# A change to a kernel

A Trainium2 kernel in raw Bass. Each change is traced through the code before it is run; then its result is given, and at the end why.

## The inputs

From the reference program:

~~~python
D_MODEL = 1024
BATCH = 1
SEQ = 1024
DEPTH = 1
HEAD_DIM = 64
N_HEADS = 8
N_KV_HEADS = 2
GQA_GROUP = N_HEADS // N_KV_HEADS
ATTN_WIDTH = N_HEADS * HEAD_DIM
KV_WIDTH = N_KV_HEADS * HEAD_DIM
POOL_WIDTH = D_MODEL // 2
POOL_WINDOWS = (2, 4, 8, 16)
N_POOL_GROUPS = len(POOL_WINDOWS)
POOL_GROUP_DIM = POOL_WIDTH // N_POOL_GROUPS
MAX_POOL_WINDOW = max(POOL_WINDOWS)
IN_WIDTH = ATTN_WIDTH + 2 * KV_WIDTH + POOL_WIDTH
MIX_WIDTH = ATTN_WIDTH + POOL_WIDTH
WINDOW = 128
BLOCK = 128
ROT_DIM = HEAD_DIM // 4
ROPE_THETA = 500000.0
D_FF = 4 * D_MODEL
N_MOD = 6
EPS = 1e-6
MAX_START = 1024
kernel_name = "hybrid_swa_sink_pool_adaln_block"
_drawn_inputs = setup_inputs
def setup_inputs(seed: int = 0) -> dict:
    key = jax.random.key(seed)
    ks = jax.random.split(key, 20)
    f32 = jnp.float32
    nrm = lambda k, shape, s: jax.random.normal(k, shape, f32) * s
    x = nrm(ks[0], (BATCH, SEQ, D_MODEL), 1.0)
    c = nrm(ks[1], (BATCH, D_MODEL), 1.0)
    start = jax.random.randint(ks[2], (BATCH, 1), 0, MAX_START, dtype=jnp.int32)
    positions = (start + jnp.arange(SEQ, dtype=jnp.int32)[None, :]).astype(jnp.int32)
    return {
        "x": x,
        "c": c,
        "positions": positions,
        "w_ada": nrm(ks[3], (DEPTH, D_MODEL, N_MOD * D_MODEL), 0.5 * D_MODEL ** -0.5),
        "b_ada": nrm(ks[4], (DEPTH, N_MOD * D_MODEL), 0.01),
        "norm1_g": 1.0 + nrm(ks[5], (DEPTH, D_MODEL), 0.05),
        "w_in": nrm(ks[6], (DEPTH, D_MODEL, IN_WIDTH), D_MODEL ** -0.5),
        "q_norm_g": 1.0 + nrm(ks[7], (DEPTH, HEAD_DIM), 0.05),
        "k_norm_g": 1.0 + nrm(ks[8], (DEPTH, HEAD_DIM), 0.05),
        "attn_sinks": nrm(ks[9], (DEPTH, N_HEADS), 0.5),
        "pool_w": nrm(ks[10], (DEPTH, N_POOL_GROUPS, POOL_GROUP_DIM, POOL_GROUP_DIM), POOL_GROUP_DIM ** -0.5),
        "pool_scale": 1.0 + nrm(ks[11], (DEPTH, POOL_WIDTH), 0.1),
        "w_o": nrm(ks[12], (DEPTH, MIX_WIDTH, D_MODEL), MIX_WIDTH ** -0.5),
        "norm2_g": 1.0 + nrm(ks[13], (DEPTH, D_MODEL), 0.05),
        "w_mlp_in": nrm(ks[14], (DEPTH, D_MODEL, D_FF), D_MODEL ** -0.5),
        "w_mlp_out": nrm(ks[15], (DEPTH, D_FF, D_MODEL), D_FF ** -0.5),
    }
def setup_inputs(seed=0):
    import zlib
    import numpy as np
    out = dict(_drawn_inputs(seed))
    spreads = {}
    factors = {'b_ada': 3.505,
     'norm1_g': 5.162,
     'q_norm_g': 8.0,
     'k_norm_g': 8.0,
     'attn_sinks': 200.0,
     'pool_scale': 2.726,
     'norm2_g': 7.256}
    for name, (base, spread) in spreads.items():
        noise = np.random.default_rng([zlib.crc32(name.encode()), seed]).standard_normal(out[name].shape)
        drawn = base * np.exp(spread * noise) if base else spread * noise
        out[name] = __import__('jax').numpy.asarray(drawn.astype(out[name].dtype))
    for name, factor in factors.items():
        out[name] = (out[name] * factor).astype(out[name].dtype)
    return out
~~~

## The kernel

This version passes the check below. Parts that the changes do not touch are left out, as marked.

~~~python
from contextlib import ExitStack
import concourse.bass as bass
import numpy as np
from concourse import mybir
P = 128
F32 = mybir.dt.float32
F32R = mybir.dt.float32r
BF16 = mybir.dt.bfloat16
I32 = mybir.dt.int32
ALU = mybir.AluOpType
ACT = mybir.ActivationFunctionType
AX_X = mybir.AxisListType.X
HEAD_DIM = 64
# ... lines 14 to 22 left out
SH1, SC1, G1, SH2, SC2, G2 = range(6)
# ... lines 24 to 33 left out
def build(nc, x, c, positions, w_ada, b_ada, norm1_g, w_in, q_norm_g, k_norm_g, attn_sinks,
          pool_w, pool_scale, w_o, norm2_g, w_mlp_in, w_mlp_out, out):
    S, D = x.shape[1], x.shape[2]
    IN = w_in.shape[2]
    FF = w_mlp_in.shape[2]
    NH = attn_sinks.shape[1]
    PW = pool_scale.shape[1]
    AW = NH * HEAD_DIM
    KVW = (IN - AW - PW) // 2
# ... lines 43 to 46 left out
    KD = D // P
    NBLK = FF // FB
    NK = KD // 2
# ... lines 50 to 52 left out
    QKV = AW + 2 * KVW
# ... lines 54 to 57 left out
    wada = w_ada[0].rearrange("(p k) n -> p k n", k=KD)
# ... lines 59 to 62 left out
    with ExitStack() as ctx:
        def sem(name):
            return ctx.enter_context(nc.semaphore(name))
        def sb(name, shape, dt=F32):
            return ctx.enter_context(nc.sbuf_tensor(name, shape, dt))
        KB = 1024
        def over(name, shape, at, dt=F32):
            with ExitStack() as hold:
                if at:
                    hold.enter_context(nc.sbuf_tensor(name + "_below", [P, at // 4], F32))
                return hold.enter_context(nc.sbuf_tensor(name, shape, dt))
        ident = sb("ident", [P, P])
        ones = sb("ones", [P, P])
        small = sb("small", [P, 256])
        cols = sb("cols", [P, 72])
        a1, b1, a2, b2 = (small[:, 8 * j:8 * j + 8] for j in range(4))
        silu = small[:, 32:40]
# ... lines 80 to 96 left out
        AT_SLOTS, AT_RAW, AT_ACC, AT_R, AT_H, AT_TOP = 0, 32 * KB, 48 * KB, 52 * KB, 132 * KB, 196 * KB
        slots = over("slots", [P, NT, D], AT_SLOTS)
        raw = over("raw", [P, RING, 1024], AT_RAW)
        acc = over("acc", [P, D], AT_ACC)
        with ExitStack() as mix_ctx:
            mix_ctx.enter_context(nc.sbuf_tensor("below_mix", [P, AT_R // 4], F32))
            def mb(name, shape, dt=F32):
                return mix_ctx.enter_context(nc.sbuf_tensor(name, shape, dt))
# ... lines 105 to 117 left out
            usb = mb("u_rows", [P, 2, PW])
# ... lines 119 to 142 left out
        TL = over("t_sums_lo", [P, 3, NK, HS], AT_SLOTS, F32R)
        TH = over("t_sums_hi", [P, 3, NK, HS], AT_R + 36 * KB, F32R)
# ... lines 145 to 160 left out
        act_scr = nc.dram_tensor("act_scratch", [7, NBLK, P, HS], F32, kind="Internal").ap()
        x2_scr = nc.dram_tensor("x2_scratch", [NT, P, D], F32, kind="Internal").ap()
        psum = ctx.enter_context(nc.psum_tensor("psum", [P, 8, 512], F32))
        windows = psum[:, 1:3, 0:2 * BAND].rearrange("p b (g s) -> p b g s", s=BAND)
        def bank(j):
# ... lines 166 to 175 stand in the diff
            stream += [(job, k) for k in range(KD)]
        stream += [("wo", k) for k in range(KD)]
        stream += [("x", k) for k in range(KD)]
        stream += [("w1", 0), ("w1", 1), ("w1", 2), ("w1", 3)]
        place = {piece: n for n, piece in enumerate(stream)}
        assert EARLY % WIDE == RING and (len(stream) - EARLY) % RING == 0
# ... lines 182 to 187 stand in the diff
        def buffer_of(n):
            if n < EARLY:
# ... lines 190 to 196 left out
        c_in, rows_in, params_in = sem("c_in"), sem("rows_in"), sem("params_in")
        x_in = [sem("x_in0"), sem("x_in1")]
        ident_made = sem("ident_made")
        rows_turned = sem("rows_turned")
        cols_ready = sem("cols_ready")
# ... lines 202 to 206 left out
        posf_ready = sem("posf_ready")
        mask_ready = sem("mask_ready")
        mod_summed = sem("mod_summed")
# ... lines 210 to 216 stand in the diff
        wqkv_hi, wqkv_lo = sem("wqkv_hi"), sem("wqkv_lo")
        wo_hi = sem("wo_hi")
# ... lines 219 to 221 left out
        h_half, h_hi, h_lo = [sem("h_half0"), sem("h_half1")], sem("h_hi"), sem("h_lo")
        u_done, u_kept = sem("u_done"), sem("u_kept")
        band_done, pooled_kept, pout_done, pout_kept = sem("band_done"), sem("pooled_kept"), sem("pout_done"), sem("pout_kept")
        carry_added, carry_kept = sem("carry_added"), sem("carry_kept")
        q_done, kv_done = sem("q_done"), sem("kv_done")
# ... lines 227 to 257 left out
        block = ctx.enter_context(nc.Block())
        def hT(t):
# ... lines 260 to 265 stand in the diff
            return bank(7) if kv == 0 and i < NT - 2 else bank(0)
        def p_blocks(i, kv, blk=None):
# ... lines 268 to 273 left out
        HEAD = 2
# ... lines 275 to 279 left out
        HEAD_QUAD = {"C11": "A11", "C21": "A12", "C12": "S1", "C22": "A22"}
# ... lines 281 to 284 left out
        DOWN = ("P1", "P6", "P2", "P7", "P5", "P4", "P3")
# ... lines 286 to 334 left out
        def raw2_landed(eng, n):
            loads = sum(1 + len(W2_LOADS[step_name(m)]) for m in range(n % RAWS2, n + 1, RAWS2))
            eng.wait_ge(raw2_in[n % RAWS2], 16 * loads)
        def w2_summed_by(eng, n):
            if step_name(n) in ("P6", "P5", "P4", "P3"):
                eng.wait_ge(w2_summed, sum(step_name(m) in ("P6", "P5", "P4", "P3") for m in range(n + 1)))
        POOL_STEPS = (0, 2, 4)
        def op2_made(eng, n):
            if n in POOL_STEPS:
                eng.wait_ge(op2_lo_pool, POOL_STEPS.index(n) + 1)
            else:
                eng.wait_ge(op2_lo_dve, n + 1 - sum(m < n for m in POOL_STEPS))
        class Chain:
            def __init__(self, eng, s, base=0):
                self.eng, self.s, self.n, self.base = eng, s, 0, base
            def step(self, ins):
                ins.then_inc(self.s, 1)
                self.n += 1
            def wait(self):
                self.eng.wait_ge(self.s, self.base + self.n)
        def x2_part(i):
            return 0 if i < 4 else 1 if i < 7 else 2
        def landed(eng, piece):
            n = place[piece]
            buf, use, _ = buffer_of(n)
            eng.wait_ge(raw_in[buf], 16 * use)
            return piece_at(n)
        def wo_lo_made(eng, k):
            if k in WO_DVE:
                eng.wait_ge(wo_lo_dve, WO_DVE.index(k) + 1)
            else:
                eng.wait_ge(wo_lo_pool, WO_POOL.index(k) + 1)
        def freed(eng, n):
            before = buffer_of(n)[2]
            if before < 0:
# ... lines 370 to 376 stand in the diff
                eng.wait_ge(x2_ready, k + 1)
            elif kind == "wo":
                wo_lo_made(eng, k)
            else:
                eng.wait_ge({"wu": wu_lo, "wqkv": wqkv_lo}[kind], k + 1)
        def source(kind, k):
            if kind == "wu":
                return win[:, 2 * k:2 * k + 2, QKV:IN]
            if kind == "wqkv":
                return win[:, k, 0:QKV]
            if kind == "wo":
                return wo[:, k, :]
            if kind == "x":
                return x_rows[k * P:(k + 1) * P, :]
# ... lines 391 to 399 stand in the diff
            if kind == "w1":
                return a.rearrange("p (k n) -> p k n", k=4)
            return a
        rows = pr[:, 0, :, :].rearrange("p h n -> p (h n)")[:, 0:P]
        posi = pr[:, 1, :, :].rearrange("p h n -> p (h n)")[:, 0:P].bitcast(I32)
        scale_row = pr[:, 1, :, :].rearrange("p h n -> p (h n)")[:, 512:1024]
        cin = small[:, 192:200]
        acc_sc = squares[:, :]
# ... lines 408 to 410 left out
        def _(sp):
            def load(n):
                kind, k = stream[n]
                freed(sp, n)
# ... lines 415 to 427 stand in the diff
            sp.dma_start(scale_row, pool_scale.to_broadcast([P, PW])).then_inc(params_in, 16)
            sp.dma_start(poolw[:, :, :], pool_w[0].rearrange("g c d -> c g d")).then_inc(params_in, 16)
# ... lines 430 to 440 left out
            for n in range(place[("wo", 0)], len(stream)):
                kind, k = stream[n]
                if (kind, k) == ("wo", 4):
                    sp.wait_ge(kv_done, NT)
                    sp.dma_start(g1b[:, :], b_ada[:, G1 * D:G1 * D + D].to_broadcast([P, D])).then_inc(g1_in, 16)
# ... lines 446 to 459 left out
            def load_g2(k):
# ... lines 461 to 464 left out
                if k == KD:
                    sp.dma_start(g2in[:, :], b_ada[:, G2 * D:G2 * D + D].to_broadcast([P, D])).then_inc(g2_in, 16)
                else:
                    sp.dma_start(g2in[:, :], source("g2", k)).then_inc(g2_in, 16)
            def store_head(b, quad):
                c_ = {q: c for c, q in HEAD_QUAD.items()}
# ... lines 471 to 557 left out
            for j in range(4):
                sp.wait_ge(y_mixed, Y_COUNT["Y12", j])
                sp.dma_start(out_rows[j * P:(j + 1) * P, HS:D], yU[:, j, :]).then_inc(out_quad[2], 16)
# ... lines 561 to 564 left out
        def _(act):
            act.wait_ge(c_in, 16)
            nc.scalar.activation(ctmp, cin, ACT.Exp, scale=-1.0).then_inc(exp_c, 1)
            act.dma_start(rows[0:48, :], b_ada[0].rearrange("(j p) -> j p", p=P)).then_inc(rows_in, 16)
            act.dma_start(rows[48:56, :], norm1_g[0].rearrange("(j p) -> j p", p=P)).then_inc(rows_in, 16)
            act.dma_start(rows[56:64, :], norm2_g[0].rearrange("(j p) -> j p", p=P)).then_inc(rows_in, 16)
            act.dma_start(posi[64:72, :], positions[0].rearrange("(j p) -> j p", p=P)).then_inc(rows_in, 16)
            def square_x(t):
                act.wait_ge(x_in[t % 2], 16 * (t // 2 + 1))
                if t >= 1:
                    act.wait_ge(x_squared, t)
                if t >= 4:
                    act.wait_ge(qk_sums, t - 1)
                nc.scalar.activation(junk if t < 4 else junk_late, xh[:, t % 2, :], ACT.Square,
                                     accum_out=ssx[:, t:t + 1]).then_inc(x_squared, 1)
            def scale_x(t):
# ... lines 581 to 594 stand in the diff
                elif t == 2:
                    act.wait_ge(kv_done, 1)
                act.wait_ge(h_half[h], t + 1)
                nc.scalar.copy(hT(t)[0][:, 4 * h:4 * h + 4, :], xh[:, t % 2, 512 * h:512 * h + 512]
                               .rearrange("p (k n) -> p k n", n=P)).then_inc(h_hi, 1)
            def hi_wu(j):
                a = landed(act, ("wu", j))
                nc.scalar.copy(wih[:, 2 * j:2 * j + 2, QKV:IN], a.rearrange("p (k n) -> p k n", k=2)).then_inc(wu_hi, 1)
            def hi_wqkv(k):
                a = landed(act, ("wqkv", k))
                nc.scalar.copy(wih[:, k, 0:QKV], a[:, 0:QKV]).then_inc(wqkv_hi, 1)
            square_x(0)
            square_x(1)
# ... lines 608 to 627 stand in the diff
                    act.wait_ge(pv_done, 2 * i + kv - 1)
                for blk in range(1 if i == 0 else 2):
                    nc.scalar.copy(pTh[:, kv, blk, :, :].rearrange("p h q -> p (h q)"), bank(4 + blk)).then_inc(pT_hi, 1)
# ... lines 631 to 652 left out
            def hi_qk(i):
# ... lines 654 to 660 left out
                nc.scalar.copy(kT[:, :, 0, i % 2, :],
                               psum[:, 2, 0:NKV * P].rearrange("p (g n) -> p g n", g=NKV)).then_inc(qk_hi, 1)
            def keep_pout(i):
                act.wait_ge(pout_done, i + 1)
                nc.scalar.copy(slots[:, i, D - PW:D], bank(7)).then_inc(pout_kept, 1)
            def hi_wo(k):
                a = landed(act, ("wo", k))
                nc.scalar.copy(woh[:, k, :], a).then_inc(wo_hi, 1)
            def hi_mix(i, h):
# ... lines 670 to 675 left out
                nc.scalar.copy(mTh[:, 4 * h:4 * h + 4, :],
                               slots[:, i, 512 * h:512 * h + 512].rearrange("p (k n) -> p k n", n=P)).then_inc(mix_hi, 1)
            def keep_u(t):
# ... lines 679 to 685 stand in the diff
                    act.wait_ge(qk_sums, t)
                nc.scalar.activation(squares[:, 0:AW], bank(6), ACT.Square).then_inc(q_squared, 1)
            def square_kv(t):
                act.wait_ge(kv_done, t + 1)
                if t >= 1:
                    act.wait_ge(qk_sums, t)
                nc.scalar.activation(squares[:, AW:AW + KVW], psum[:, 3, 0:KVW], ACT.Square).then_inc(kv_squared, 1)
            def hi_v(t):
                if t >= 4:
                    act.wait_ge(pv_done, 2 * (t - 2))
                nc.scalar.copy(vv[:, t % 4, :, 0, :],
                               psum[:, 3, KVW:2 * KVW].rearrange("p (g d) -> p g d", g=NKV)).then_inc(v_hi, 1)
            def keep_pooled(t):
                act.wait_ge(band_done, t + 1)
                if t < 2:
                    act.wait_ge(x_squared, t + 3)
                nc.scalar.copy(pooledT[:, :].rearrange("p (b g s) -> p b g s", b=2, s=P),
                               windows[:, :, :, 0:P]).then_inc(pooled_kept, 1)
            def sines():
                act.wait_ge(angles_ready, 1)
                for j, at in ((1, 0), (2, 0), (0, ANG), (3, ANG)):
# ... lines 707 to 720 stand in the diff
            keep_pout(0)
            square_x(3)
# ... lines 723 to 725 left out
            scale_x(3)
            keep_u(2)
# ... lines 728 to 940 left out
            for b in range(HEAD, NBLK):
                last = b + 1 == NBLK
# ... lines 943 to 968 left out
        def _(dve):
            own_d = Chain(dve, own["dve"])
            v = nc.vector
            v.memset(ones[:, :], 1.0).then_inc(ident_made, 1)
            dve.wait_ge(exp_c, 1)
            own_d.step(v.tensor_scalar(ctmp, ctmp, 1.0, None, ALU.add))
            own_d.wait()
            own_d.step(v.reciprocal(ctmp, ctmp))
            own_d.wait()
            own_d.step(v.tensor_tensor(silu, cin, ctmp, ALU.mult))
            own_d.wait()
            def add_piece(target_acc, piece, k, done):
                a = landed(dve, piece)
                if k == 0:
                    v.tensor_scalar(target_acc, a, silu[:, 0:1], None, ALU.mult).then_inc(done, 1)
                else:
                    v.scalar_tensor_tensor(out=target_acc, in0=a, scalar=silu[:, k:k + 1], in1=target_acc,
                                           op0=ALU.mult, op1=ALU.add).then_inc(done, 1)
            def angles():
                a0, a1_, a2_ = (ang[:, j * ANG:(j + 1) * ANG] for j in range(3))
                a3 = ang[:, 3 * ANG:4 * ANG]
                inv = (np.float32(ROPE_THETA) ** (-np.arange(0, ROT_DIM, 2, dtype=np.float32) / np.float32(ROT_DIM)))
                for f in range(HALF):
                    ins = v.tensor_scalar(a0.rearrange("p (t f) -> p t f", f=HALF)[:, :, f], cols[:, 64:72],
                                          float(inv[f]), None, ALU.mult)
                own_d.step(ins)
                own_d.wait()
                own_d.step(v.tensor_scalar(a1_, a0, float(1 / (2 * np.pi)), ROUND_MAGIC, ALU.mult, ALU.add))
                own_d.wait()
                own_d.step(v.tensor_scalar(a2_, a1_, -ROUND_MAGIC, None, ALU.add))
                own_d.wait()
                for part in (TWO_PI_1, TWO_PI_2, TWO_PI_3):
                    own_d.step(v.scalar_tensor_tensor(out=a0, in0=a2_, scalar=-part, in1=a0, op0=ALU.mult, op1=ALU.add))
                    own_d.wait()
                own_d.step(v.tensor_scalar(a0, a0, PI_LIMIT, -PI_LIMIT, ALU.min, ALU.max))
                own_d.wait()
                own_d.step(v.tensor_scalar(a3, a0, -1.0, None, ALU.mult))
                own_d.wait()
# ... lines 1007 to 1050 stand in the diff
                    ins = v.tensor_scalar(xh[:, t % 2, k * P:(k + 1) * P], xT_banks(t)[:, k * P:(k + 1) * P],
# ... lines 1052 to 1058 stand in the diff
            def lo_wu(j):
                a = landed(dve, ("wu", j))
                dve.wait_ge(wu_hi, j + 1)
                v.tensor_tensor(wil[:, 2 * j:2 * j + 2, QKV:IN], a.rearrange("p (k n) -> p k n", k=2),
                                wih[:, 2 * j:2 * j + 2, QKV:IN].bitcast(F32), ALU.subtract).then_inc(wu_lo, 1)
            def lo_wqkv(k):
# ... lines 1065 to 1086 stand in the diff
                    dve.wait_ge(pT_hi, p_blocks(i, kv, blk))
                    v.tensor_tensor(pTl[:, kv, blk, :, :].rearrange("p h q -> p (h q)"), bank(4 + blk),
                                    pTh[:, kv, blk, :, :].rearrange("p h q -> p (h q)").bitcast(F32),
                                    ALU.subtract).then_inc(pT_lo, 1)
            def maxes(i, kv):
# ... lines 1092 to 1104 left out
                own_d.wait()
                own_d.step(v.scalar_tensor_tensor(out=mr[:, g], in0=mx[:, g], scalar=-1.0, in1=rq(i)[:, g],
                                                  op0=ALU.mult, op1=ALU.mult))
                own_d.wait()
                own_d.step(v.tensor_tensor(negm[:, g], mr[:, g], nsink[:, g], ALU.min))
                own_d.wait()
                v.tensor_tensor(earg[:, g], sink[:, g], negm[:, g], ALU.add).then_inc(max_ready, 1)
            def dens(i, kv):
# ... lines 1113 to 1115 left out
                own_d.wait()
# ... lines 1117 to 1137 left out
            def add_carry(t):
                dve.wait_ge(pooled_kept, t + 1)
                c4 = carry[:, :, :].rearrange("p (b g) s -> p b g s", b=2)
                if t >= 1:
                    head = pooledT[:, :].rearrange("p (b g s) -> p b g s", b=2, s=P)[:, :, :, 0:MAX_WINDOW]
                    dve.wait_ge(carry_kept, t)
                    v.tensor_tensor(head, head, c4, ALU.add).then_inc(carry_added, 1)
                    dve.wait_ge(carry_added, t)
                v.tensor_copy(c4, windows[:, :, :, P:BAND]).then_inc(carry_kept, 1)
            def add_job_pieces(pieces):
                for n in pieces:
# ... lines 1149 to 1155 stand in the diff
            def sum_qk(t):
                dve.wait_ge(q_squared, t + 1)
                dve.wait_ge(kv_squared, t + 1)
                v.tensor_reduce(ssq, squares[:, 0:AW + KVW]
                                .rearrange("p (h d) -> p h d", d=HEAD_DIM), AX_X, ALU.add).then_inc(qk_sums, 1)
            def gain_q(t):
# ... lines 1162 to 1164 left out
                v.tensor_tensor(qkn[:, 0:NH, :], bank(6).rearrange("p (h d) -> p h d", d=HEAD_DIM),
                                bcast(gqk[:, 0, :], 1, NH), ALU.mult).then_inc(q_gained, 1)
            def norm_k(t):
# ... lines 1168 to 1175 left out
                v.tensor_tensor(vv[:, t % 4, :, 1, :],
                                psum[:, 3, KVW:2 * KVW].rearrange("p (g d) -> p g d", g=NKV),
                                vv[:, t % 4, :, 0, :].bitcast(F32), ALU.subtract).then_inc(v_lo, 1)
            dve.wait_ge(params_in, 16 * 5)
            own_d.step(v.tensor_scalar(nsink, sink, -1.0, None, ALU.mult))
            v.tensor_tensor(poolw[:, :, :].rearrange("p g d -> p (g d)"),
                            poolw[:, :, :].rearrange("p g d -> p (g d)"), scale_row, ALU.mult).then_inc(poolw_ready, 1)
            own_d.step(v.tensor_scalar(gqk[:, 0, :], gqk[:, 0, :], SCALE, None, ALU.mult))
# ... lines 1184 to 1190 stand in the diff
            add_carry(0)
            lo_h(2, 0)
            lo_h(2, 1)
# ... lines 1194 to 1199 left out
            for t in range(2, NT):
                maxes(t - 2, 0)
# ... lines 1202 to 1210 stand in the diff
                        own_d.step(v.scalar_tensor_tensor(out=a2, in0=a2, scalar=1.0, in1=cols[:, 56:64],
                                                          op0=ALU.add, op1=ALU.mult))
                        own_d.wait()
# ... lines 1214 to 1250 left out
            def make_x2(i):
                dve.wait_ge(wo_used, 2 * i + 2)
                v.tensor_tensor(slots[:, i, :], banks(1 if i % 2 else 6), g1b[:, :], ALU.mult).then_inc(x2_gated, 1)
                a = landed(dve, ("x", i))
                dve.wait_ge(x2_gated, i + 1)
# ... lines 1256 to 1262 stand in the diff
                if k == 0:
                    v.tensor_scalar(acc[:, :], g2in[:, :], silu[:, 0:1], None, ALU.mult).then_inc(job_summed, 1)
                else:
# ... lines 1266 to 1272 stand in the diff
            maxes(NT - 2, 0)
            lo_wo(2)
# ... lines 1275 to 1278 left out
            lo_wo(4)
            lo_qk(NT - 1)
# ... lines 1281 to 1291 stand in the diff
            lo_mix(2, 0)
            maxes(NT - 1, 0)
# ... lines 1294 to 1307 left out
            def sum_pair(j):
# ... lines 1309 to 1314 left out
                at = slice(j * P, (j + 1) * P)
                b12, b22 = h2F[:, NK + j, 1, 0:NK, :], h2F[:, NK + j, 1, NK:KD, :]
                own_d.step(v.tensor_tensor(TF[:, 0, :, at], b12, f32(h2T[:, j, 0, 0:NK, :]), ALU.subtract))
                own_d.wait()
                v.tensor_tensor(TF[:, 0, :, at], TF[:, 0, :, at], f32(h2T[:, j, 1, 0:NK, :]), ALU.subtract).then_inc(t_made, 1)
                dve.wait_ge(t_made, 2 * j + 1)
                v.tensor_tensor(TF[:, 1, :, at], b22, TF[:, 0, :, at], ALU.subtract).then_inc(t_made, 1)
            def by_tile(a):
                return a.rearrange("p k (i s) -> p i k s", s=P)
            def sum_fourth():
# ... lines 1325 to 1329 left out
                own_d.wait()
# ... lines 1331 to 1467 left out
            def gather(n, j):
                name, first = DOWN[n], 4 * (n % 2)
# ... lines 1470 to 1686 left out
        def _(pe):
            mm = nc.tensor.matmul
            def tr(o, i, rows_=P):
                return nc.tensor.transpose(o, i, ident[0:rows_, 0:rows_])
            def three(o, wh, wl, ah, al, first, last, adds=False):
                mm(o, wh, ah, start=first, stop=False, skip_group_check=adds)
                mm(o, wh, al, start=False, stop=False, skip_group_check=adds)
                return mm(o, wl, ah, start=False, stop=last, skip_group_check=adds)
            def turn_x(t):
                pe.wait_ge(x_scaled, t + 1)
# ... lines 1697 to 1719 stand in the diff
                if kv:
                    pe.wait_ge(pT_lo, p_blocks(i, 0))
# ... lines 1722 to 1740 left out
            def score(i, kv):
# ... lines 1742 to 1745 left out
                else:
                    pe.wait_ge(h_half[1], 3)
# ... lines 1748 to 1757 left out
            def project_u(t):
                if t >= 1:
                    pe.wait_ge(u_kept, t)
                if t >= 3:
                    pe.wait_ge(attn_kept, 2 * (t - 2))
                project(bank(0), QKV, IN, t, u=True).then_inc(u_done, 1)
# ... lines 1764 to 1785 left out
            def pool_windows(t):
                pe.wait_ge(u_kept, t + 1)
# ... lines 1788 to 1791 left out
                elif t + 1 < NT:
                    pe.wait_ge(h_half[0], t + 2)
                    pe.wait_ge(h_half[1], t + 2)
                else:
                    pe.wait_ge(qk_lo, t)
                for j in range(NP):
                    ins = mm(windows[:, j // 2, j % 2, :], usb[:, t % 2, j * P:(j + 1) * P], band[:, j, :],
                             start=True, stop=True)
                ins.then_inc(band_done, 1)
            pe.wait_ge(ident_made, 2)
# ... lines 1802 to 1825 stand in the diff
            pool_out(0)
            pe.wait_ge(v_lo, 1)
            project(psum[:, 3, 0:2 * KVW], AW, QKV, 1).then_inc(kv_done, 1)
            turn_qk(0)
            project_u(2)
# ... lines 1831 to 1833 left out
            for t in range(2, NT):
                if t >= 3:
                    project_u(t)
                if t in (3, 5):
                    pe.wait_ge(job_summed, 8 * (t // 2))
                    pe.wait_ge(carry_kept, t)
# ... lines 1840 to 1846 stand in the diff
                else:
                    turn_qk(t - 1)
                pe.wait_ge(q_gained, t)
                project(bank(6), 0, AW, t).then_inc(q_done, 1)
                if t == 2:
                    for h in range(2):
                        pe.wait_ge(h_half[h], 4)
# ... lines 1854 to 1859 left out
                project(psum[:, 3, 0:2 * KVW], AW, QKV, t).then_inc(kv_done, 1)
# ... lines 1861 to 1864 left out
                pe.wait_ge(u_kept, t + 1)
# ... lines 1866 to 1869 left out
            def project_out(i, k):
                pair = 1 if i % 2 else 6
                if k == 0:
# ... lines 1873 to 1879 stand in the diff
                if i == 0:
# ... lines 1881 to 1883 left out
                for n in range(2):
                    ins = three(bank(pair + n), mTh[:, k, :], mTl[:, k, :], woh[:, k, 512 * n:512 * n + 512],
# ... lines 1886 to 1909 left out
            def gate_rows(pair):
                for n in range(2):
                    ins = mm(bank(pair + n), ones[:, :], acc[:, 512 * n:512 * n + 512], start=True, stop=True)
                ins.then_inc(mod_turned, 1)
# ... lines 1914 to 1962 left out
            def up_product(b, name):
# ... lines 1964 to 1972 left out
                elif b < HEAD + 2:
                    pe.wait_ge(head_relu, max(n + 1 for n, out_ in enumerate(HEAD_OUT) if HEAD_BANK[out_] == o))
                elif name == "P1":
                    pe.wait_ge(c11_relu, kept_count(b - 2))
                else:
                    pe.wait_ge(up_mixed, mix_count(b - 2, {"P6": "U3", "P5": "C12", "P4": "C21"}[name]))
# ... lines 1979 to 1985 stand in the diff
                        x = {"P5": 0, "P6": 1, "P4": 2}[name]
                        h, l, to = TH[:, x, k, :], TL[:, x, k, :], bank(o)
                    else:
                        i, kk = {"P1": (0, k), "P2": (0, NK + k), "P3": (NK, NK + k), "P7": (NK, k)}[name]
                        h, l = h2T[:, i:i + 4, 0, kk, :], h2T[:, i:i + 4, 1, kk, :]
                        to = bank(o).rearrange("p (i s) -> p i s", s=P)
# ... lines 1992 to 2003 left out
            for b in range(2):
                for c_ in ("C11", "C21"):
# ... lines 2006 to 2009 left out
                    head_half(b, c_, "A" + c_[1] + "2", early, NK, False, True).then_inc(head_done, 1)
# ... lines 2011 to 2026 left out
            for b in range(HEAD, NBLK):
                for name in UP_NEXT:
                    up_product(b, name)
                    n = b - HEAD - KD - 1
                    if n in (0, 1) and name == "P6":
                        at = 3 if b % 2 else 7
# ... lines 2033 to 2035 left out
            def down_tile(n, j):
                name, p, f = step_name(n), n // NBLK, n % NBLK
                first = 4 * (p % 2)
# ... lines 2039 to 2052 left out
                cut = slice(j * P, (j + 1) * P)
# ... lines 2054 to 2077 left out
~~~

## The check

Each version is built for the chip and then run in the instruction-level simulator with its race detector on. The run must end, and the outputs must be finite and agree with the reference within bounds. A version can fail by a data race, a semaphore race, a deadlock, NaN or inf, wrong values, a read of memory that it has not written, or a refusal by the build. The simulator fills memory that was never written with NaN and refuses most reads of bytes that still belong to an earlier tile.

## Change 1, to the kernel above

~~~diff
--- before.py
+++ after.py
@@ -166,10 +166,12 @@
             return psum[:, j, :]
         def banks(j):
             return psum[:, j:j + 2, :].rearrange("p b n -> p (b n)")
-        stream = [("sh1", k) for k in range(KD)]
-        stream += [("sc1", k) for k in range(KD)]
-        stream += [("wu", k) for k in range(KD // 2)]
-        stream += [("wqkv", k) for k in range(KD)]
+        stream = []
+        for h in range(2):
+            stream += [("sh1", 4 * h + j) for j in range(4)]
+            stream += [("sc1", 4 * h + j) for j in range(4)]
+            stream += [("wu", 2 * h + j) for j in range(2)]
+            stream += [("wqkv", 4 * h + j) for j in range(4)]
         EARLY = len(stream)
         WIDE = RING + NT
         for job in ("sh2", "sc2", "g1"):
@@ -182,6 +184,7 @@
         EARLY_USE = EARLY // WIDE + 1
         MLP_USE = EARLY_USE + (len(stream) - 4 - EARLY) // RING
         WO_POOL, WO_DVE = (0, 5, 6), (1, 2, 3, 4, 7)
+        SC1_DVE = 6
         JOB_LOADS = (4, 4, 4, 3, 4, 4, 1, 0)
         adaln_jobs = ("sh2", "sc2", "g1", "g2")
         mod_of = {"sh1": SH1, "sc1": SC1, "g1": G1, "sh2": SH2, "sc2": SC2, "g2": G2}
@@ -210,7 +213,8 @@
         job_summed = sem("job_summed")
         g1_in = sem("g1_in")
         mod_turned = sem("mod_turned")
-        sc1_turned = sem("sc1_turned")
+        cols_summed = sem("cols_summed")
+        sc1_used, b1_ready = sem("sc1_used"), sem("b1_ready")
         mod_taken = sem("mod_taken")
         a1_ready = sem("a1_ready")
         wu_hi, wu_lo = sem("wu_hi"), sem("wu_lo")
@@ -260,6 +264,10 @@
             return (hT1[:, 0, :, :], hT1[:, 1, :, :]) if t == 1 else (hTh, hTl)
         def rq(t):
             return rqs[:, NHD_ROOTS * (t % 3):NHD_ROOTS * (t % 3) + NHD_ROOTS]
+        def h_count(t, h):
+            return (2 * h + t if t < 2 else 2 * t + h) + 1
+        def u_bank(t):
+            return bank(4 if t == 1 else 0)
         def xT_banks(t):
             return banks({0: 6, 1: 4, 2: 4}.get(t, 1))
         def attn_bank(i, kv):
@@ -370,7 +378,10 @@
                 return
             kind, k = stream[before]
             if kind in ("sh1", "sc1"):
-                eng.wait_ge(mod_summed, k + 1 + (KD if kind == "sc1" else 0) + (kind == "sc1" and k == KD - 1))
+                if kind == "sc1" and k >= SC1_DVE:
+                    eng.wait_ge(sc1_used, k - SC1_DVE + 1)
+                else:
+                    eng.wait_ge(mod_summed, 16 * (k // 4) + 8 * (kind == "sc1") + 2 * (k % 4) + 2)
             elif kind in adaln_jobs:
                 eng.wait_ge(job_summed, KD * adaln_jobs.index(kind) + k + 1)
             elif kind == "x":
@@ -391,9 +402,12 @@
             if kind == "w1":
                 return w1[:, NK * (k % 2):NK * (k % 2) + NK, FB * (k // 2):FB * (k // 2) + FB]
             m = mod_of[kind]
+            if kind in ("sh1", "sc1"):
+                at = m * D + 512 * (k // 4)
+                return wada[:, 2 * (k % 4):2 * (k % 4) + 2, at:at + 512]
             return wada[:, k, m * D:(m + 1) * D]
         def target(kind, a):
-            if kind == "wu":
+            if kind in ("wu", "sh1", "sc1"):
                 return a.rearrange("p (k n) -> p k n", k=2)
             if kind == "wqkv":
                 return a[:, 0:QKV]
@@ -415,13 +429,13 @@
                 sp.dma_start(target(kind, piece_at(n)), source(kind, k)).then_inc(raw_in[buffer_of(n)[0]], 16)
             def load_x(t):
                 if t >= 2:
-                    sp.wait_ge(h_lo, 2 * (t - 1))
+                    sp.wait_ge(h_lo, h_count(t - 2, 1))
                 sp.dma_start(xh[:, t % 2, :], x_rows[t * P:(t + 1) * P, :]).then_inc(x_in[t % 2], 16)
             sp.dma_start(cin, c[0].rearrange("(p k) -> p k", k=KD)).then_inc(c_in, 16)
             first_job = place[("sh2", 0)]
             for n in range(first_job):
                 load(n)
-                if n == 7:
+                if n == 3:
                     load_x(0)
                     load_x(1)
             load_x(2)
@@ -581,14 +595,14 @@
                 act.wait_ge(x_root, max(t, 1))
                 nc.scalar.activation(xh[:, t % 2, :], xh[:, t % 2, :], ACT.Copy,
                                      scale=rx[:, t:t + 1]).then_inc(x_scaled, 1)
-            def make_h_half(t):
-                if t == 0:
-                    act.wait_ge(a1_ready, 2)
+            def make_h_one(h):
+                t = 1
+                act.wait_ge(a1_ready, h + 1)
                 act.wait_ge(x_turned, t + 1)
-                for k in range(NK, KD):
+                for k in range(4 * h, 4 * h + 4):
                     ins = nc.scalar.activation(xh[:, t % 2, k * P:(k + 1) * P], xT_banks(t)[:, k * P:(k + 1) * P],
                                                ACT.Identity, bias=b1[:, k:k + 1], scale=a1[:, k:k + 1])
-                ins.then_inc(h_half[1], 1)
+                ins.then_inc(h_half[h], 1)
             def hi_h(t, h):
                 if t >= 3:
                     act.wait_ge(kv_done, t)
@@ -608,20 +622,20 @@
             scale_x(0)
             scale_x(1)
             hi_wu(0)
+            hi_h(0, 0)
             hi_wu(1)
-            hi_h(0, 0)
-            make_h_half(0)
-            hi_h(0, 1)
+            make_h_one(0)
+            hi_h(1, 0)
+            for k in range(4):
+                hi_wqkv(k)
             hi_wu(2)
             hi_wu(3)
-            for k in range(5):
+            hi_h(0, 1)
+            make_h_one(1)
+            hi_wqkv(4)
+            hi_h(1, 1)
+            for k in range(5, KD):
                 hi_wqkv(k)
-            make_h_half(1)
-            hi_wqkv(5)
-            hi_h(1, 0)
-            hi_wqkv(6)
-            hi_wqkv(7)
-            hi_h(1, 1)
             def hi_pT(i, kv):
                 act.wait_ge(p_turned, 2 * i + kv + 1)
                 if i >= 1:
@@ -679,7 +693,7 @@
                 act.wait_ge(u_done, t + 1)
                 if t >= 2:
                     act.wait_ge(band_done, t - 1)
-                nc.scalar.copy(usb[:, t % 2, :], bank(0)).then_inc(u_kept, 1)
+                nc.scalar.copy(usb[:, t % 2, :], u_bank(t)).then_inc(u_kept, 1)
             def square_q(t):
                 act.wait_ge(q_done, t + 1)
                 if t >= 1:
@@ -707,14 +721,14 @@
                     nc.scalar.activation(trig[:, :, j, :], ang[:, at:at + ANG].rearrange("p (t f) -> p t f", f=HALF),
                                          ACT.Sin).then_inc(trig_ready, 1)
             keep_u(0)
-            square_x(2)
             square_q(0)
             square_kv(0)
             hi_v(0)
+            square_x(2)
+            keep_u(1)
+            scale_x(2)
+            keep_pooled(0)
             sines()
-            scale_x(2)
-            keep_u(1)
-            keep_pooled(0)
             hi_h(2, 0)
             hi_h(2, 1)
             square_q(1)
@@ -1007,44 +1021,38 @@
                 own_d.step(v.tensor_tensor(a3, a3, a0, ALU.max))
                 own_d.wait()
                 v.tensor_scalar(a1_, a3, -1.0, float(np.pi / 2), ALU.mult, ALU.add).then_inc(angles_ready, 1)
-            for n in range(2 * KD):
-                if n >= 1:
-                    dve.wait_ge(mod_summed, n)
-                if n < KD:
-                    add_piece(acc[:, :], ("sh1", n), n, mod_summed)
-                elif n < 2 * KD - 1:
-                    add_piece(acc_sc, ("sc1", n - KD), n - KD, mod_summed)
-                else:
-                    a = landed(dve, ("sc1", KD - 1))
-                    for h in range(2):
-                        cut = slice(512 * h, 512 * h + 512)
-                        v.scalar_tensor_tensor(out=acc_sc[:, cut], in0=a[:, cut], scalar=silu[:, KD - 1:KD],
-                                               in1=acc_sc[:, cut], op0=ALU.mult, op1=ALU.add).then_inc(mod_summed, 1)
-                if n == 4:
-                    dve.wait_ge(rows_in, 16 * 4)
-                    v.tensor_copy(rows[64:72, :], posi[64:72, :]).then_inc(posf_ready, 1)
-                if n == KD + 2:
-                    dve.wait_ge(rows_turned, 1)
-                    v.tensor_copy(cols[:, :], psum[:, 4, 0:72]).then_inc(cols_ready, 1)
-                if n == 2 * KD - 4:
-                    dve.wait_ge(cols_ready, 1)
-                    dve.wait_ge(mod_turned, 1)
-                    v.tensor_reduce(b1, banks(0).rearrange("p (k n) -> p k n", n=P), AX_X, ALU.add).then_inc(mod_taken, 1)
-                    dve.wait_ge(mod_taken, 1)
-                    own_d.step(v.tensor_tensor(b1, b1, cols[:, 8 * SH1:8 * SH1 + 8], ALU.add))
+            summed = 0
+            def add_half(kind, k):
+                nonlocal summed
+                h, a = k // 4, landed(dve, (kind, k))
+                to = (acc if kind == "sh1" else acc_sc)[:, 512 * h:512 * h + 512]
+                for j in range(2):
+                    c_ = 2 * (k % 4) + j
+                    if summed >= 1:
+                        dve.wait_ge(mod_summed, summed)
+                    if c_ == 0:
+                        v.tensor_scalar(to, a[:, 0:512], silu[:, 0:1], None, ALU.mult).then_inc(mod_summed, 1)
+                    else:
+                        v.scalar_tensor_tensor(out=to, in0=a[:, 512 * j:512 * j + 512], scalar=silu[:, c_:c_ + 1],
+                                               in1=to, op0=ALU.mult, op1=ALU.add).then_inc(mod_summed, 1)
+                    summed += 1
+            def shift_1(h):
+                c4 = slice(4 * h, 4 * h + 4)
+                dve.wait_ge(cols_summed, 2 * h + 1)
+                v.tensor_tensor(b1[:, c4], psum[:, 1, 4 * h:4 * h + 4],
+                                cols[:, 8 * SH1 + 4 * h:8 * SH1 + 4 * h + 4], ALU.add).then_inc(b1_ready, 1)
             def scale_1(h):
                 c4 = slice(4 * h, 4 * h + 4)
-                dve.wait_ge(sc1_turned, h + 1)
-                own_d.step(v.tensor_reduce(a1[:, c4], bank(2 + h).rearrange("p (k n) -> p k n", n=P), AX_X, ALU.add))
-                own_d.wait()
-                own_d.step(v.tensor_tensor(a1[:, c4], a1[:, c4],
+                dve.wait_ge(b1_ready, h + 1)
+                dve.wait_ge(cols_summed, 2 * h + 2)
+                own_d.step(v.tensor_tensor(a1[:, c4], psum[:, 2, 4 * h:4 * h + 4],
                                            cols[:, 8 * SC1 + 4 * h:8 * SC1 + 4 * h + 4], ALU.add))
                 own_d.wait()
                 v.scalar_tensor_tensor(out=a1[:, c4], in0=a1[:, c4], scalar=1.0, in1=cols[:, 48 + 4 * h:52 + 4 * h],
                                        op0=ALU.add, op1=ALU.mult).then_inc(a1_ready, 1)
             def make_h(t, h):
                 if t == 0:
-                    dve.wait_ge(a1_ready, 1)
+                    dve.wait_ge(a1_ready, h + 1)
                 if h == 0:
                     dve.wait_ge(x_turned, t + 1)
                 for k in range(4 * h, 4 * h + 4):
@@ -1052,7 +1060,7 @@
                                           a1[:, k:k + 1], b1[:, k:k + 1], ALU.mult, ALU.add)
                 ins.then_inc(h_half[h], 1)
             def lo_h(t, h):
-                dve.wait_ge(h_hi, 2 * t + h + 1)
+                dve.wait_ge(h_hi, h_count(t, h))
                 v.tensor_tensor(hT(t)[1][:, 4 * h:4 * h + 4, :],
                                 xh[:, t % 2, 512 * h:512 * h + 512].rearrange("p (k n) -> p k n", n=P),
                                 hT(t)[0][:, 4 * h:4 * h + 4, :].bitcast(F32), ALU.subtract).then_inc(h_lo, 1)
@@ -1065,22 +1073,45 @@
                 a = landed(dve, ("wqkv", k))
                 dve.wait_ge(wqkv_hi, k + 1)
                 v.tensor_tensor(wil[:, k, 0:QKV], a[:, 0:QKV], wih[:, k, 0:QKV].bitcast(F32), ALU.subtract).then_inc(wqkv_lo, 1)
+            add_half("sh1", 0)
+            add_half("sh1", 1)
+            dve.wait_ge(rows_in, 16 * 4)
+            v.tensor_copy(rows[64:72, :], posi[64:72, :]).then_inc(posf_ready, 1)
+            add_half("sh1", 2)
+            add_half("sh1", 3)
+            dve.wait_ge(rows_turned, 1)
+            v.tensor_copy(cols[:, :], psum[:, 4, 0:72]).then_inc(cols_ready, 1)
+            dve.wait_ge(cols_ready, 1)
+            angles()
+            for k in range(4):
+                add_half("sc1", k)
+            shift_1(0)
             scale_1(0)
             make_h(0, 0)
-            scale_1(1)
             lo_wu(0)
             lo_h(0, 0)
             lo_wu(1)
+            add_half("sh1", 4)
+            lo_h(1, 0)
+            lo_wqkv(0)
+            lo_wqkv(1)
+            add_half("sh1", 5)
+            lo_wqkv(2)
+            lo_wqkv(3)
+            add_half("sh1", 6)
+            add_half("sh1", 7)
+            for k in range(4, SC1_DVE):
+                add_half("sc1", k)
+            shift_1(1)
+            scale_1(1)
+            make_h(0, 1)
+            lo_wu(2)
             lo_h(0, 1)
-            lo_wu(2)
             lo_wu(3)
-            for k in range(4):
+            lo_wqkv(4)
+            lo_h(1, 1)
+            for k in range(5, KD):
                 lo_wqkv(k)
-            make_h(1, 0)
-            for k in range(4, KD):
-                lo_wqkv(k)
-            lo_h(1, 0)
-            lo_h(1, 1)
             def lo_pT(i, kv):
                 nb = 1 if i == 0 else 2
                 for blk in range(nb):
@@ -1149,7 +1180,7 @@
                     if n >= 1:
                         dve.wait_ge(job_summed, n)
                     if n in (8, 16):
-                        dve.wait_ge(mod_turned, n // 8 + 1)
+                        dve.wait_ge(mod_turned, n // 8)
                     add_piece(acc[:, :], (adaln_jobs[n // 8], n % 8), n % 8, job_summed)
             early_pieces = ([], [], range(4, 6), [], range(11, 13), range(15, 16), range(18, 20), range(22, 24))
             late_pieces = (range(0, 4), [], range(6, 8), range(8, 11), range(13, 15), range(16, 18), range(20, 22), [])
@@ -1184,7 +1215,6 @@
             own_d.wait()
             gain_q(0)
             sum_qk(0)
-            angles()
             norm_k(0)
             make_h(2, 0)
             make_h(2, 1)
@@ -1202,9 +1232,9 @@
                 add_job_pieces(early_pieces[t])
                 if t in (3, 5):
                     dst, m = (b2, SH2) if t == 3 else (a2, SC2)
-                    dve.wait_ge(mod_turned, t // 2 + 1)
+                    dve.wait_ge(mod_turned, t // 2)
                     v.tensor_reduce(dst, banks(1).rearrange("p (k n) -> p k n", n=P), AX_X, ALU.add).then_inc(mod_taken, 1)
-                    dve.wait_ge(mod_taken, t // 2 + 1)
+                    dve.wait_ge(mod_taken, t // 2)
                     own_d.step(v.tensor_tensor(dst, dst, cols[:, 8 * m:8 * m + 8], ALU.add))
                     own_d.wait()
                     if t == 5:
@@ -1256,7 +1286,7 @@
                 v.tensor_tensor(slots[:, i, :], slots[:, i, :], a, ALU.add).then_inc(x2_ready, 1)
             def add_g2(k):
                 if k == 0:
-                    dve.wait_ge(mod_turned, 4)
+                    dve.wait_ge(mod_turned, 3)
                 else:
                     dve.wait_ge(job_summed, 24 + k)
                 dve.wait_ge(g2_in, 16 * (k + 1))
@@ -1266,7 +1296,7 @@
                     v.scalar_tensor_tensor(out=acc[:, :], in0=g2in[:, :], scalar=silu[:, k:k + 1], in1=acc[:, :],
                                            op0=ALU.mult, op1=ALU.add).then_inc(job_summed, 1)
             def keep_g2(n, at):
-                dve.wait_ge(mod_turned, 5 + n)
+                dve.wait_ge(mod_turned, 4 + n)
                 dve.wait_ge(g2_in, 16 * (KD + 1))
                 v.tensor_tensor(g2b[:, HS * n:HS * n + HS], bank(at), g2in[:, HS * n:HS * n + HS],
                                 ALU.add).then_inc(mod_taken, 1)
@@ -1281,11 +1311,11 @@
             dens(NT - 2, 1)
             lo_pT(NT - 2, 0)
             lo_wo(7)
-            dve.wait_ge(mod_turned, 4)
+            dve.wait_ge(mod_turned, 3)
             dve.wait_ge(g1_in, 16)
             v.tensor_tensor(g1b[:, :], banks(1), g1b[:, :], ALU.add).then_inc(mod_taken, 1)
             lo_mix(1, 0)
-            dve.wait_ge(mod_taken, 4)
+            dve.wait_ge(mod_taken, 3)
             make_x2(0)
             lo_mix(1, 1)
             lo_pT(NT - 2, 1)
@@ -1697,23 +1727,27 @@
                 for k in range(KD):
                     ins = tr(xT_banks(t)[:, k * P:(k + 1) * P], xh[:, t % 2, k * P:(k + 1) * P])
                 ins.then_inc(x_turned, 1)
-            def keep_clock(n, at):
+            def keep_clock(n, at, c_=0):
                 for _ in range(n):
-                    mm(psum[:, at, 0:P], ident[:, :], ident[:, :], start=True, stop=True)
+                    mm(psum[:, at, c_:c_ + P], ident[:, :], ident[:, :], start=True, stop=True)
             def turn_sums(o, sums):
                 for k in range(o.shape[1] // P):
                     ins = tr(o[:, k * P:(k + 1) * P], sums[:, k * P:(k + 1) * P])
                 return ins
-            def project(o, a, b, t, u=False):
-                for k in range(KD):
+            def project_half(o, a, b, t, half, u=False):
+                for k in range(4 * half, 4 * half + 4):
                     if u and k % 4 == 0:
-                        pe.wait_ge(h_lo, 2 * t + k // 4 + 1)
+                        pe.wait_ge(h_lo, h_count(t, half))
                     if t == 0 and u:
                         pe.wait_ge(wu_lo, k // 2 + 1)
                     if t == 0 and not u:
                         pe.wait_ge(wqkv_lo, k + 1)
                     h, l = hT(t)
                     ins = three(o, h[:, k, :], l[:, k, :], wih[:, k, a:b], wil[:, k, a:b], k == 0, k == KD - 1)
+                return ins
+            def project(o, a, b, t, u=False):
+                for h in range(2):
+                    ins = project_half(o, a, b, t, h, u)
                 return ins
             def turn_p(i, kv):
                 pe.wait_ge(normed, 2 * i + kv + 1)
@@ -1802,24 +1836,49 @@
             pe.wait_ge(rows_in, 16 * 4)
             pe.wait_ge(posf_ready, 1)
             tr(psum[:, 4, 0:72], rows[0:72, :], 72).then_inc(rows_turned, 1)
-            pe.wait_ge(mod_summed, KD)
-            turn_sums(banks(0), acc).then_inc(mod_turned, 1)
-            pe.wait_ge(mod_summed, 2 * KD - 5)
+            def column_sum(at, n, a, by, first, last):
+                return mm(psum[:, at, n:n + 1], a, by, start=first, stop=last, skip_group_check=True)
+            def sum_columns(at, sums, h):
+                for n in range(4 * h, 4 * h + 4):
+                    ins = column_sum(at, n, sums[:, n * P:(n + 1) * P], ones[:, 0:1], True, True)
+                ins.then_inc(cols_summed, 1)
+            pe.wait_ge(mod_summed, 8)
+            sum_columns(1, acc, 0)
             keep_clock(8, 2)
             turn_x(0)
             pe.wait_ge(cols_ready, 1)
             turn_x(1)
-            keep_clock(6, 2)
-            for h in range(2):
-                pe.wait_ge(mod_summed, 2 * KD + h)
-                turn_sums(bank(2 + h), acc_sc[:, 512 * h:512 * h + 512]).then_inc(sc1_turned, 1)
-            pe.wait_ge(mod_taken, 1)
+            pe.wait_ge(mod_summed, 12)
+            keep_clock(8, 2)
+            pe.wait_ge(mod_summed, 16)
+            sum_columns(2, acc_sc, 0)
             keep_clock(14, 0)
-            project_u(0)
-            project(bank(6), 0, AW, 0).then_inc(q_done, 1)
-            project(psum[:, 3, 0:2 * KVW], AW, QKV, 0).then_inc(kv_done, 1)
-            project_u(1)
+            project_half(bank(0), QKV, IN, 0, 0, u=True)
+            project_half(u_bank(1), QKV, IN, 1, 0, u=True)
+            project_half(bank(6), 0, AW, 0, 0)
+            project_half(psum[:, 3, 0:2 * KVW], AW, QKV, 0, 0)
+            pe.wait_ge(mod_summed, 24)
+            sum_columns(1, acc, 1)
+            for k in range(SC1_DVE, KD):
+                a = landed(pe, ("sc1", k))
+                for j in range(2):
+                    c_ = 2 * (k % 4) + j
+                    for n in range(4):
+                        ins = column_sum(2, 4 + n, a[:, 512 * j + n * P:512 * j + (n + 1) * P], silu[:, c_:c_ + 1],
+                                         c_ == 2 * (SC1_DVE % 4) and n == 0, False)
+                ins.then_inc(sc1_used, 1)
+            pe.wait_ge(mod_summed, 28)
+            for n in range(4, 8):
+                ins = column_sum(2, n, acc_sc[:, n * P:(n + 1) * P], ones[:, 0:1], False, True)
+            ins.then_inc(cols_summed, 1)
+            pe.wait_ge(b1_ready, 2)
+            keep_clock(14, 1)
+            project_half(bank(0), QKV, IN, 0, 1, u=True).then_inc(u_done, 1)
+            project_half(bank(6), 0, AW, 0, 1).then_inc(q_done, 1)
+            project_half(psum[:, 3, 0:2 * KVW], AW, QKV, 0, 1).then_inc(kv_done, 1)
+            project_half(u_bank(1), QKV, IN, 1, 1, u=True).then_inc(u_done, 1)
             pool_windows(0)
+            pe.wait_ge(u_kept, 2)
             turn_x(2)
             pe.wait_ge(q_gained, 1)
             project(bank(6), 0, AW, 1).then_inc(q_done, 1)
@@ -1840,7 +1899,7 @@
                     turn_sums(banks(1), acc).then_inc(mod_turned, 1)
                 score(t - 2, 1)
                 if t in (3, 5):
-                    pe.wait_ge(mod_taken, t // 2 + 1)
+                    pe.wait_ge(mod_taken, t // 2)
                 if t == 2:
                     pe.wait_ge(carry_kept, 2)
                     turn_x(3)
@@ -1873,7 +1932,7 @@
                     if i >= 2:
                         pe.wait_ge(x2_gated, i - 1)
                     elif i == 1:
-                        pe.wait_ge(mod_taken, 4)
+                        pe.wait_ge(mod_taken, 3)
                     else:
                         pe.wait_ge(q_gained, NT)
                         pe.wait_ge(pout_kept, NT)
@@ -1979,7 +2038,7 @@
                 if b == HEAD and name in ("P5", "P6", "P7", "P4"):
                     pe.wait_ge(t_lo, {"P5": 1, "P4": 2, "P6": 3, "P7": 4}[name])
                 if b in (HEAD + KD + 2, HEAD + KD + 3) and name == "P4":
-                    pe.wait_ge(mod_taken, b - HEAD - KD + 3)
+                    pe.wait_ge(mod_taken, b - HEAD - KD + 2)
                 w = w1op[:, w1_slot(b, name), :, :, :]
                 for k in range(NK):
                     if name in ("P5", "P6", "P4"):
~~~

### Trace

1. Hunks in order.
- `stream`: sh1/sc1/wu/wqkv reordered into two halves. Still 28 early pieces.
- `SC1_DVE = 6`; semaphores `cols_summed`, `sc1_used`, `b1_ready` replace `sc1_turned`.
- `h_count`, `u_bank` (bank 4 for t=1) added.
- `freed`, `source`, `target`: new counts and shapes for sh1/sc1.
- `load_x`: waits by `h_count`; x0/x1 issued after piece 3.
- ACT: `make_h_one` replaces `make_h_half`; order of hi steps, `square_x(2)`, `keep_u(1)`, `scale_x(2)`, `sines` changed; `keep_u` reads `u_bank`.
- DVE: `add_half`, `shift_1`, `scale_1`, `angles()` moved early, lo order changed.
- `mod_turned`/`mod_taken` counts lowered by one.
- PE: `project_half`, column sums in banks 1 and 2, new opening order.

2. Piece contents. `source` gives rows-chunks 2(k%4), +1 and columns 512(k//4)..+512, a [P,2,512] block; `target` views 1024 as (2,512). `add_half` uses `a[:, 512*j:...]` with `silu[:, 2*(k%4)+j]`. k=0: chunks 0,1. k=5: chunks 2,3 of half 1. k=7: chunks 6,7. Every chunk is met once per half.

3. `mod_summed` counts: sh1 0-3 gives 8, sc1 0-3 gives 16, sh1 4-7 gives 24, sc1 4-5 gives 28. `freed`: sh1 4 gives 16+0+0+2 = 18, sc1 5 gives 16+8+2+2 = 28. PE waits 8, 12, 16, 24, 28 meet these.

4. Does the load order deadlock? The sizes RING=4 and NT=8 (16 KB and 32 KB over 4 KB) give WIDE=12, and 28%12=4 satisfies the assert. Stream numbers: sh1 0-3 at 0-3, sc1 at 4-7, wu 8-9, wqkv 10-13, sh1 4-7 at 14-17, sc1 at 18-21, wu 22-23, wqkv 24-27. Load 14 needs piece 2, load 20 needs `wu_lo` 1, load 22 needs `wqkv_lo` 1, load 25 needs `wqkv_lo` 4, load 26 needs `mod_summed` 18, load 27 needs 20. DVE performs lo_wu 0,1, sh1 4, lo_wqkv 0,1, sh1 5, lo_wqkv 2,3 without needing any piece above 15, so all are released. Load 28 reuses the buffer of 24 and waits `wqkv_lo` 5. No cycle.

5. ACT against DVE. ACT: hi_wu0, hi_h(0,0), hi_wu1, make_h_one(0), hi_h(1,0), hi_wqkv 0-3, hi_wu 2,3, hi_h(0,1), make_h_one(1), hi_wqkv4, hi_h(1,1), hi_wqkv 5-7. `hi_wu(2)` needs piece 22, freed by `lo_wqkv(0)`, itself after `hi_wqkv(0)`. `hi_wqkv(4)` needs `wqkv_lo` 3, which precedes. `h_hi` increments as (0,0),(1,0),(0,1),(1,1); `h_count` gives 1,2,3,4, and DVE's `lo_h` calls have that order. From t=2, 5 and 6 follow.

6. Can two engines' increments of `h_half` confuse a wait? DVE makes the first; ACT makes the second only after `hi_h(0,h)` waited for 1. DVE's third comes after `lo_h(1,h)`, which waited through `h_hi`. The values are ordered.

7. xh reuse: `load_x(2)` waits `h_count(0,1)` = 3, `load_x(3)` waits 4, `load_x(4)` waits 6. Each names the last reader of that half of `xh`.

8. Column sums. `mm(o, sums[:, n*P:...], ones[:, 0:1])` gives out[m] = sum over p, one fp32 column. Bank 1 columns 0-3, then bank 2 columns 0-3, each with start and stop. `cols_summed` becomes 1 and 2; `shift_1(0)` waits 1, `scale_1(0)` waits 2. Half 1 gives 3 and 4, and the waits are 3 and 4. Both DVE adds take one PSUM input.

9. Accumulation in bank 2, half 1. k=6: c_=4, so start holds only at c_=4, n=0. That clears the bank's bits, not data. n=1..3 find clear bits and overwrite; k=6 j=1 and k=7 add; then `acc_sc` columns 512-1023, holding chunks 0-3, add with `ones`. The Trainium skill's page on PSUM states exactly this: first_mm once, disjoint columns afterwards. Columns 0-3 keep data and were already read: DVE's `scale_1(0)` precedes `mod_summed` 24, which PE awaits. `sc1_used` 1 and 2 match `freed` for k=6 and 7.

10. Is any PSUM bank touched by two engines at once? `keep_clock(8, 2)` precedes any reader of bank 2. While DVE reads bank 2 in `scale_1(0)`, PE is in bank 0. `shift_1(1)` reads bank 1; PE then works in bank 2 and waits `b1_ready` 2 before `keep_clock(14, 1)`. `scale_1(1)` reads bank 2 while PE is in bank 1, then PE waits `h_lo` 3, which follows `make_h(0,1)`. Clean.

11. Bank 4 as `u_bank(1)`. It held `cols` (copied before `turn_x(1)`) and the first half of xT for t=1. `project_half(u_bank(1), ..., 1, 0)` waits `h_lo` 2, after `make_h_one(0)` read bank 4; `make_h_one(1)` reads bank 5. `turn_x(2)` rewrites 4 and 5 after `pe.wait_ge(u_kept, 2)`. Bank 6 first half likewise follows `make_h(0,0)`, while `make_h(0,1)` reads bank 7. Banks 0, 3, 4, 6 hold open groups with no other start in them.

12. Projection inputs: t=0 u waits `wu_lo` 1,2 then 3,4; qkv waits `wqkv_lo` 1-4 then 5-8; t=1 half 1 waits `h_lo` 4, so the later t=1 q and kv need none. `kv_done` 1 comes after every t=0 use of hTh, so `hi_h(2, h)` is safe. Start is at k=0 and stop at k=7 across halves.

13. Slots now last hold sh1 6,7, sc1 4-7, wu 2,3. Does a later writer of slots meet the PE read of sc1 6,7? Those reads complete before `cols_summed` 4, then `a1_ready` 2, then ACT and all later outputs. `squares` is rewritten by `square_q(0)` after `q_done` 1, past PE's `acc_sc` read. `acc` is rewritten by sh2 on DVE after `cols_summed` 3.

14. Shifted counts: turns at t=3,5 give `mod_turned` 1,2; g1 gives 3; g2 gives 4,5. Waits `n // 8`, `t // 2`, 3, `4 + n` agree. `mod_taken` 1,2,3,4,5; PE's `b - HEAD - KD + 2` is 4,5. Agreed.

15. ACT's moved steps. `keep_pooled(0)` waits `x_squared` 3, produced by `square_x(2)` before it. `keep_u(1)` needs `u_done` 2 only. `sines` now follows `keep_pooled(0)` and `scale_x(2)`. If whoever makes `x_root` 2 waited for `trig_ready` first, this would hang; those lines, and the first branch in `pool_windows`, are left out. No printed line shows such a wait.

16. `angles()` reads `cols[:, 64:72]` after `cols_ready` and writes `ang` much earlier. Whether `ang` overlaps something live then (for instance `squares`) is in left-out lines.

17. Weighing: counts, banks and order close on every printed line. The riskiest new access is PE writing bank 4 for t=1, closed by `h_lo` 2 and `u_kept` 2. What remains is the unseen placement of `ang` and the producer of `x_root`. A pass is expected.

Verdict before the run: it passes the check (chance of passing: 76 in 100).

### Result

The version passed the check.

## Why change 1 passed

A near version failed with a data race:

~~~text
PsumBankConflict: PSUM bank conflict (core 0): PE WRITE(psum) and the earlier DVE READ(psum) both use PSUM bank 1, partitions 0-31, and nothing orders them: the earlier instruction is DVE instruction #67 and engine PE is only synchronized with DVE instructions through #66.
Prior Instruction I-3027 : DVE TensorTensor wait:S[cols_summed]>=3 out=[dt.float32@small_set+12:[[256, 128], [1, 4]]] in=[dt.float32@psum_set+516:[[4096, 128], [1, 4]], dt.float32@cols_set+4:[[72, 128], [1, 4]]] op=AluOpType.add  update:S[own_dve]++1
[cut]
~~~

From that version to this one:

~~~diff
--- before.py
+++ after.py
@@ -215,5 +215,5 @@
         mod_turned = sem("mod_turned")
         cols_summed = sem("cols_summed")
-        sc1_used = sem("sc1_used")
+        sc1_used, b1_ready = sem("sc1_used"), sem("b1_ready")
         mod_taken = sem("mod_taken")
         a1_ready = sem("a1_ready")
@@ -1040,8 +1040,9 @@
                 c4 = slice(4 * h, 4 * h + 4)
                 dve.wait_ge(cols_summed, 2 * h + 1)
-                own_d.step(v.tensor_tensor(b1[:, c4], psum[:, 1, 4 * h:4 * h + 4],
-                                           cols[:, 8 * SH1 + 4 * h:8 * SH1 + 4 * h + 4], ALU.add))
+                v.tensor_tensor(b1[:, c4], psum[:, 1, 4 * h:4 * h + 4],
+                                cols[:, 8 * SH1 + 4 * h:8 * SH1 + 4 * h + 4], ALU.add).then_inc(b1_ready, 1)
             def scale_1(h):
                 c4 = slice(4 * h, 4 * h + 4)
+                dve.wait_ge(b1_ready, h + 1)
                 dve.wait_ge(cols_summed, 2 * h + 2)
                 own_d.step(v.tensor_tensor(a1[:, c4], psum[:, 2, 4 * h:4 * h + 4],
@@ -1871,5 +1872,6 @@
                 ins = column_sum(2, n, acc_sc[:, n * P:(n + 1) * P], ones[:, 0:1], False, True)
             ins.then_inc(cols_summed, 1)
-            keep_clock(14, 1, P)
+            pe.wait_ge(b1_ready, 2)
+            keep_clock(14, 1)
             project_half(bank(0), QKV, IN, 0, 1, u=True).then_inc(u_done, 1)
             project_half(bank(6), 0, AW, 0, 1).then_inc(q_done, 1)
~~~

The place that could most easily have broken is PSUM bank 1. `shift_1(1)` on DVE reads `psum[:, 1, 4:8]` once `cols_summed` reaches 3. PE meanwhile continues in bank 2 and then fills time with `keep_clock(14, 1)`, which writes bank 1. The line that orders the two is `pe.wait_ge(b1_ready, 2)`, since `b1_ready` is raised by that very read.

The near version had no such wait and issued `keep_clock(14, 1, P)`, in columns 128 to 255 of the same bank. Its message names the DVE TensorTensor with `wait:S[cols_summed]>=3`, which is `shift_1(1)`. It says PE was synchronized only through DVE #66, while the read is #67. That fits PE's last DVE wait, `mod_summed` 28, whose increment comes just before the read. The PE write is not named; it is likely the first matmul of `keep_clock`.

The deciding rule is in the message and in the Trainium skill's page on PSUM: two engines must be kept apart by bank and quadrant, and disjoint columns do not help. Once the wait stands, the return to columns 0 to 127 is harmless.

The trace in hindsight. The forecast was right. Step 10 decided it: it pairs the bank 1 read in `shift_1(1)` with `keep_clock(14, 1)` and cites the wait on `b1_ready` 2. Step 17 ranks the bank 4 write as riskiest, while the near run broke at bank 1, already closed in step 10.

Step 4's buffer mapping, and the `RING` and `NT` values behind it, rest on left-out lines. Steps 15 and 16 left open who produces `x_root` and where `ang` lies. The pass shows no hang and no reported overlap for either in the simulator; a chip run is not run.

To carry over. When filler matmuls or a new group are sent to a PSUM bank that another engine has just been given to read, look for a wait that covers that read, such as one on a semaphore raised by the read itself. Different columns of the same bank do not separate the two.
